# A change to a kernel

A Trainium2 kernel in raw Bass. Each change is traced through the code before it is run; then its result is given, and at the end why.

## The inputs

From the reference program:

~~~python
D_MODEL = 1024
BATCH = 1
SEQ = 512
DEPTH = 2
SSM_GROUP = 16
N_GROUPS = D_MODEL // SSM_GROUP
SSM_STATE = 64
N_HEADS = 16
HEAD_DIM = D_MODEL // N_HEADS
ATTN_DIM = N_HEADS * HEAD_DIM
D_FF = 4 * D_MODEL
Q_BLOCK = 128
N_A_LAYERS = DEPTH // 2
N_B_LAYERS = DEPTH - N_A_LAYERS
RMS_EPS = 1e-6
DT_MIN = 1e-3
DT_MAX = 1e-1
DEPTH_2 = 1
MEM_LEN = 256
DIFF_HEADS = 8
DIFF_HEAD_DIM = 64
DIFF_V_DIM = 2 * DIFF_HEAD_DIM
DIFF_QK_WIDTH = DIFF_HEADS * 2 * DIFF_HEAD_DIM
DIFF_WIDTH = DIFF_HEADS * DIFF_V_DIM
CONV_WIDTH = D_MODEL
CONV_K = 3
MEM_HEADS = 4
MEM_HEAD_DIM = 256
MEM_WIDTH = MEM_HEADS * MEM_HEAD_DIM
N_BRANCH = 3
D_FF_2 = 4 * D_MODEL
NORM_EPS = 1e-6
MASK_VALUE = -1e30
SPLIT_SIZES = (DIFF_QK_WIDTH, DIFF_QK_WIDTH, DIFF_WIDTH, 3 * CONV_WIDTH, MEM_WIDTH, N_BRANCH * D_MODEL)
SPLIT_POINTS = tuple(int(v) for v in np.cumsum(SPLIT_SIZES)[:-1])
PROJ_WIDTH = int(sum(SPLIT_SIZES))
_drawn_inputs = setup_inputs
def setup_inputs(seed=0):
    out = dict(first_inputs(seed))
    for name, value in second_inputs(seed + 1).items():
        if name != "x":
            out[name + "_2"] = value
    return out
def setup_inputs(seed=0):
    import zlib
    import numpy as np
    out = dict(_drawn_inputs(seed))
    spreads = {}
    factors = {'ssm_a_re': 64.0,
     'norm_mem_g_2': 8.0,
     'q_norm_g_2': 6.577,
     'k_norm_g_2': 6.163,
     'lam_k1_2': 2.997,
     'lam_q2_2': 24.141,
     'lam_k2_2': 64.0,
     'subln_g_2': 11.855,
     'mq_norm_g_2': 8.0,
     'mk_norm_g_2': 8.0,
     'norm_mlp_g_2': 3.802}
    for name, (base, spread) in spreads.items():
        noise = np.random.default_rng([zlib.crc32(name.encode()), seed]).standard_normal(out[name].shape)
        drawn = base * np.exp(spread * noise) if base else spread * noise
        out[name] = __import__('jax').numpy.asarray(drawn.astype(out[name].dtype))
    for name, factor in factors.items():
        out[name] = (out[name] * factor).astype(out[name].dtype)
    return out
~~~

## The kernel

This version passes the check below. Parts that the changes do not touch are left out, as marked.

~~~python
import math
from contextlib import ExitStack
import numpy as np
import concourse.bass as bass
from concourse import mybir
F32 = mybir.dt.float32
F32R = mybir.dt.float32r
ACT = mybir.ActivationFunctionType
ALU = mybir.AluOpType
AX = mybir.AxisListType
P = 128
D = 1024
L = 512
KC = D // P
TB = L // P
# ... lines 16 to 29 left out
HEADS = 16
HD = 64
# ... lines 32 to 35 left out
STAGES = [("glu", 16)]
# ... lines 37 to 44 left out
FIRST, COUNT, NSLAB = {}, dict(STAGES), 0
for _n, _c in STAGES:
    FIRST[_n] = NSLAB
# ... lines 48 to 51 left out
E_OFF = [P * n * (n + 1) // 2 for n in range(TB)]
PERS = [D, 256, 128]
LAM_INIT = 0.8 - 0.6 * math.exp(-0.3 * 0)
class Slab:
    def __init__(self, at, idx, it, body):
        self.at, self.idx, self.it, self.body = at, idx, it, body
    def done(self, d=0):
        n = self.at + d + 1
        return n if self.it is None else self.it * self.body + n
    def raw_full(self, d=0):
        n = 16 * ((self.at + d) // RAW + 1)
        return n if self.it is None else self.it * (16 * self.body // RAW) + n
    def chunk(self, per=1):
        n = self.idx // per
        return n if self.it is None else self.it * (self.body // per) + n
class Counts:
    def __init__(self):
        self.n, self.it, self.per = {}, None, {}
    def up(self, sem, by=1):
        self.n[sem] = self.n.get(sem, 0) + by
        return self.now(sem)
    def now(self, sem, d=0):
        n = self.n.get(sem, 0) + d
        return n if self.it is None or not self.per.get(sem) else self.it * self.per[sem] + n
def loop(eng, cnt, times, per):
    before = {s: cnt.n.get(s, 0) for s in per}
# ... lines 78 to 98 left out
def two_blocks(nc, a):
    ctx = ExitStack()
    base = 16512
    KB = 1024
    def at(name, off, shape, dt=F32):
        return nc.alloc_sbuf_tensor_at(name, [P] + list(shape), dt, offset=base + off)
    R = at("resid", 0, [KC, L])
    raw = at("w_raw", 16 * KB, [RAW, D])
    WH = at("w_hi", 32 * KB, [2, D], F32R)
    WL = at("w_lo", 40 * KB, [2, D], F32R)
    M = at("merged", 48 * KB, [KC, L])
    P1, P2, P3, P4 = (64 + 32 * i for i in range(4))
    XH, XL = at("x_hi", P1 * KB, [KC, L], F32R), at("x_lo", (P1 + 16) * KB, [KC, L], F32R)
    AH, AL = at("a_hi", P2 * KB, [KC, L], F32R), at("a_lo", (P2 + 16) * KB, [KC, L], F32R)
    QH, QL = at("q_hi", P3 * KB, [KC, L], F32R), at("q_lo", (P3 + 16) * KB, [KC, L], F32R)
# ... lines 114 to 126 stand in the diff
    D_E = [at(f"dif_e{i}", (48 + 5 * i) * KB, [NE]) for i in range(2)]
    D_PL, D_PH = at("dif_pl", 53 * KB, [NE], F32R), at("dif_ph", 58 * KB, [NE], F32R)
    CU, CY = at("conv_u", P4 * KB, [KC, L]), at("conv_y", (P4 + 16) * KB, [KC, L])
    XQ, XQG = at("x_sq", P2 * KB, [KC, L]), at("x_gain_sq", (P2 + 16) * KB, [KC, L])
    MX = at("mem_x", P2 * KB, [KC, ML])
    MXH, MXL = at("mem_xh", (P2 + 8) * KB, [KC, ML], F32R), at("mem_xl", (P2 + 16) * KB, [KC, ML], F32R)
    M_E = at("mem_e", (P2 + 8) * KB, [TB, ML])
# ... lines 134 to 144 left out
    S = ss("ssm_s", G * NK * 4, [G, NK])
# ... lines 146 to 176 left out
    T, T2, SQ, ACC, PSQ = (sm(n, [L]) for n in ("t", "t2", "sq", "acc", "psq"))
# ... lines 178 to 201 left out
    with ctx:
# ... lines 203 to 207 left out
        TRP = ctx.enter_context(nc.psum_tensor("tr", [P, 2 * 512], F32))
        TR = [TRP[:, 0:512], TRP[:, 512:1024], pb("tr2")]
# ... lines 210 to 219 left out
        def sem(name):
            return ctx.enter_context(nc.semaphore(name))
        s_raw = [sem(f"raw_full{i}") for i in range(RAW)]
        s_hi, s_lo = sem("w_hi_done"), sem("w_lo_done")
        s_used, s_evac = sem("slab_used"), sem("slab_evac")
        s_x, s_hid = sem("x_ready"), sem("hid_ready")
        s_t, s_h = sem("t_ready"), sem("h_ready")
        s_step, s_astep, s_pstep = sem("dve_step"), sem("act_step"), sem("pool_step")
        s_in = [sem(f"in{i}") for i in range(7)]
        s_out = sem("out_written")
        s_ss, s_ms, s_v, s_rt = sem("sumsq_ready"), sem("meansq_ready"), sem("var_ready"), sem("root_ready")
        s_sig, s_sq, s_tp = sem("sig_ready"), sem("square_ready"), sem("transposed")
# ... lines 232 to 237 stand in the diff
        s_k, s_kp, s_vk, s_vr, s_yk = (sem(n) for n in ("kernels_done", "kp_ready", "inflow_done", "inflow_read", "within_done"))
        s_mt = [sem(f"mt_full{i}") for i in range(2)]
        s_u, s_usq, s_usum = (sem(n) for n in ("u_ready", "u_squares", "u_sum"))
        s_pow, s_xt, s_kd = (sem(n) for n in ("powers_ready", "power_tables", "kp_d_added"))
        s_state, s_y2, s_z = (sem(n) for n in ("states_ready", "y2_done", "z_ready"))
        s_zd, s_zb = ([sem(f"{n}{i}") for i in range(ZP)] for n in ("z_dram", "zb_full"))
        s_mg = sem("merged_ready")
        s_memin = sem("mem_in")
        s_xq, s_xsum, s_xcomb = sem("x_squared"), sem("x_sums_ready"), sem("x_sums_combined")
        s_gfm, s_rnorm = sem("final_mix_ready"), sem("resid_normed")
# ... lines 248 to 257 left out
        def _(sp):
# ... lines 259 to 271 left out
            def z_load(h):
                sp.wait_ge(s_zd[h], 16 * CH)
                sp.dma_start(ZB[:, h * KC // ZP:(h + 1) * KC // ZP, :],
                             a["z"][h * D // ZP:(h + 1) * D // ZP].rearrange("(n p) t -> p n t", p=P)).then_inc(s_zb[h], 16)
# ... lines 276 to 284 left out
                with sp.Fori(first // RAW, last // RAW) as it:
                    for s in range(RAW):
                        sp.wait_ge(s_lo, it * RAW + (s + 1 - RAW))
                        load(s, it * RAW + s, s_raw[s])
# ... lines 289 to 295 stand in the diff
            loads(RAW, first)
            for n in range(first, last):
                sp.wait_ge(s_lo, n - RAW + 1)
                load(n % RAW, n, s_raw[n % RAW])
                pair, j = divmod(n - qkv0 - 6, 3)
                if 1 <= pair < HEADS // 2 and j < 2:
# ... lines 302 to 307 left out
                sp.wait_ge(s_evac, NSLAB - KC + n + 1)
                sp.dma_start(a["out"][:, n, :], R[:, n, :]).then_inc(s_out, 16)
            sp.wait_ge(s_out, 16 * KC)
# ... lines 311 to 317 stand in the diff
                    pe.wait_ge(s_evac, sl.done(-2))
                out = LIN[b][:, 0:cols]
# ... lines 320 to 326 stand in the diff
                    nc.tensor.matmul(out, WH[:, b, w], xl[:, k, 0:cols], start=False, stop=False)
                    last = nc.tensor.matmul(out, WL[:, b, w], xh[:, k, 0:cols], start=False, stop=(k == KC - 1))
                last.then_inc(s_used, 1)
            def mean_square(cols=L, wait=True):
                pe.wait_ge(s_ss, c.up(s_ss))
                nc.tensor.matmul(AUX[:, 0:cols], onesd[:], ACC[:, 0:cols], start=True, stop=True).then_inc(s_ms, 1)
# ... lines 333 to 405 left out
            def mlp(name):
                ready = chunks()
                hid0 = c.now(s_hid)
                buf = [(AH, AL), (QH, QL)]
                for part in ("up0", "up1", "down0", "up2", "down1", "up3", "down2", "down3"):
                    q = int(part[-1])
                    if part[:-1] == "up":
                        stage(f"{name}.{part}", XH, XL, L, ready, True)
                        ready = None
# ... lines 415 to 419 left out
            def to_keys(name, xh, xl, cols=L, blocks=TB):
# ... lines 421 to 426 left out
                for sl in slabs(pe, c, name, {s_x: 4}, peel=1):
                    def mid():
                        pe.wait_ge(s_evac, sl.done(-1))
                        turn((T, T2)[(sl.idx + 1) % 2], c.now(s_x, -1))
                    linear(sl, xh, xl, cols, mid if before else None)
                    before = sl
                    c.up(s_x)
                pe.wait_ge(s_evac, FIRST[name] + COUNT[name])
                turn(T2, c.now(s_x, -1))
# ... lines 436 to 449 stand in the diff
            def causal_transposes(E):
                for qb in (q for bank in BANKS for q in bank):
                    off = E_OFF[qb]
                    pe.wait_ge(s_p, c.up(s_p))
                    for kb in range(qb + 1):
                        bank, o, _ = prob_place(kb)
                        o += (qb - kb) * P
                        last = nc.tensor.transpose(TR[bank][:, o:o + P], E[:, off:off + P], ident[:])
                        off += P
                last.then_inc(s_tp, 1)
            def causal_values(out, vh, vl, ph, pl, cols):
                for kb in range(TB):
                    _, _, o = prob_place(kb)
                    n = L - kb * P
                    s = slice(o, o + n)
                    dst = out[:, kb * P:L]
                    nc.tensor.matmul(dst, vh[:, kb, cols], ph[:, s], start=(kb == 0), stop=False)
                    nc.tensor.matmul(dst, vh[:, kb, cols], pl[:, s], start=False, stop=False)
                    last = nc.tensor.matmul(dst, vl[:, kb, cols], ph[:, s], start=False, stop=(kb == TB - 1))
                last.then_inc(s_o, 1)
            def fox_scores(h):
# ... lines 471 to 485 stand in the diff
                if chunks_of[0] == 0:
                    pe.wait_ge(s_lo, sl.done())
                    pe.wait_ge(s_evac, sl.done(-2))
                b = sl.at % 2
                for k in chunks_of:
                    pe.wait_ge(s_x, X0 + 2 * (k + 1))
                    w = slice(k * P, (k + 1) * P)
                    nc.tensor.matmul(LIN[b][:], WH[:, b, w], QH[:, k, :], start=(k == 0), stop=False)
                    nc.tensor.matmul(LIN[b][:], WH[:, b, w], QL[:, k, :], start=False, stop=False)
# ... lines 495 to 533 stand in the diff
            for i in range(2, COUNT["fox_o"]):
                linear(Slab(FIRST["fox_o"] + i, i, None, 0), QH, QL)
            mlp("mlp2")
            def final_mean_squares():
                pe.wait_ge(s_xcomb, 1)
                nc.tensor.matmul(AUX[:], onesd[:], SQ[:], start=True, stop=True).then_inc(s_ms, 1)
                nc.tensor.matmul(TR[1][:], onesd[:], ACC[:], start=True, stop=True).then_inc(s_ms, 1)
            def head_norm(name, ones, xh, xl, cols=L, group=1, ready=None):
# ... lines 542 to 545 left out
                for i in range(COUNT[name]):
                    late = i == 1 and ready is not None
                    mid = None if i == 0 else final_mean_squares if late else (lambda: means(i - 1))
# ... lines 549 to 556 left out
            pe.wait_ge(s_x, c.now(s_x))
            def dif_scores(h, comp):
                rows = slice(HD * comp, HD * comp + HD)
# ... lines 560 to 570 left out
            pe.wait_ge(s_e, c.up(s_e, TB))
            dif_scores(0, 1)
            for h in range(DH):
                for i in range(2):
                    linear(Slab(FIRST["conv"] + 3 * h + i, 3 * h + i, None, 0), XH, XL)
                causal_transposes(D_E[0])
                pe.wait_ge(s_e, c.up(s_e, TB))
                if h + 1 < DH:
                    dif_scores(h + 1, 0)
                linear(Slab(FIRST["conv"] + 3 * h + 2, 3 * h + 2, None, 0), XH, XL)
                pe.wait_ge(s_pl, c.up(s_pl))
                causal_values(TR[0], VH2, VL2, D_PH, D_PL, slice(h * P, (h + 1) * P))
                if h + 1 < DH:
                    pe.wait_ge(s_e, c.up(s_e, TB))
                    dif_scores(h + 1, 1)
                pe.wait_ge(s_sq, c.up(s_sq))
                nc.tensor.matmul(AUX[:], onesd[:], SQ[:], start=True, stop=True).then_inc(s_ms, 1)
            c.up(s_x, 2 * DH)
            def mixed(name, xh, xl):
                for sl in slabs(pe, c, name, {}, peel=1):
                    if sl.idx % 2 == 0:
                        linear(sl, XH, XL)
                    else:
                        if sl.idx == 1:
                            pe.wait_ge(s_x, c.now(s_x))
# ... lines 596 to 605 left out
            def mem_scores(h):
                for qb in range(TB):
                    q = slice(qb * P, (qb + 1) * P)
                    for j in range(2):
                        ch = 2 * h + j
# ... lines 611 to 618 left out
            for h in range(MH):
                mem_gate(2 * h)
                pe.wait_ge(s_e, c.up(s_e, TB))
# ... lines 622 to 629 left out
                pe.wait_ge(s_pl, c.up(s_pl))
                if h >= 1:
                    pe.wait_ge(s_x, c.now(s_x, 2 * h))
                for j in range(2):
# ... lines 634 to 638 left out
                    last.then_inc(s_o, 1)
# ... lines 640 to 643 left out
        def _(act):
            c = Counts()
            def split_hi(sl):
                if sl.at + 2 >= NSLAB: return
                b, r = (sl.at + 2) % 2, (sl.at + 2) % RAW
                act.wait_ge(s_raw[r], sl.raw_full(2))
                if sl.at >= 0:
                    act.wait_ge(s_used, sl.done())
                nc.scalar.activation(WH[:, b, :], raw[:, r, :], ACT.Copy).then_inc(s_hi, 1)
            def f32(ap):
                return ap.bitcast(F32)
            def hi(dst, src, scale=1.0):
                nc.scalar.activation(dst, src, ACT.Copy, scale=scale).then_inc(s_h, 1)
            def root(y, ms, per=D, ready=s_ms):
                act.wait_ge(ready, c.up(ready))
# ... lines 659 to 661 left out
            def root_and_half_square(y, ms, t, per):
                root(y, ms, per)
                act.wait_ge(s_rt, c.now(s_rt))
                nc.scalar.activation(t, y, ACT.Square, scale=0.5 ** 0.5).then_inc(s_rt, 1)
# ... lines 666 to 713 left out
            def kernels(b):
# ... lines 715 to 717 left out
                for j in range(2):
                    nc.scalar.activation(KP[0:GC, b % 2, 4 * j:4 * j + 4, CH - 1:, :].rearrange("p g j c -> p g (j c)"),
                                         SC[j][0:GC, :].rearrange("p (g n) -> p g n", g=4), ACT.Copy).then_inc(s_kp, 1)
# ... lines 721 to 746 left out
            def row(t, n):
                return t[:, bass.ds(n, 1), :].rearrange("p a t -> p (a t)") if not isinstance(n, int) else t[:, n, :]
# ... lines 749 to 761 left out
            def mlp(name, next_gain, squares=False):
                root(RB[:], AUX[:])
                buf = (AH, QH)
                for part in ("up0", "up1", "down0", "up2", "down1", "up3", "down2", "down3"):
                    q = int(part[-1])
                    up = part[:-1] == "up"
                    for sl in slabs(act, c, f"{name}.{part}", {s_t: 4} if up else {}):
# ... lines 769 to 772 left out
                        elif q == QUARTERS - 1 and next_gain:
# ... lines 774 to 777 left out
                            if squares:
                                nc.scalar.activation(row(XQ, n), row(R, n), ACT.Square).then_inc(s_xq, 1)
                                nc.scalar.activation(row(XQG, n), row(R, n), ACT.Square, scale=gain("final", n)).then_inc(s_xq, 1)
            mlp("mlp1", (("mix1", XH), ("kv", AH)))
            def keys(name, dst, blocks=TB):
                for sl in slabs(act, c, name, {s_tp: 4}):
                    split_hi(sl)
                    act.wait_ge(s_tp, c.up(s_tp))
                    hi(dst[:, 0:blocks, bass.ds(sl.chunk() * P, P)], TR[0][:, 0:blocks * P].rearrange("p (b d) -> p b d", b=blocks))
            root(RB[:], AUX[:])
            split_hi(Slab(FIRST["fox_f"], 0, None, 0))
            act.dma_start(lamv[:], a["lamv"]).then_inc(s_in[3], 16)
# ... lines 790 to 815 stand in the diff
                    for qb in bank:
                        nc.scalar.activation(E[:, E_OFF[qb]:E_OFF[qb] + (qb + 1) * P], CS[qb], ACT.Exp, bias=mx[:, comp, qb:qb + 1],
                                             accum_out=sums[:, comp, qb:qb + 1]).then_inc(s_e, 1)
            def causal_hi(dst):
# ... lines 820 to 854 stand in the diff
                    split_hi(sl)
                    act.wait_ge(s_evac, sl.done())
                    hi(row(XH, sl.chunk()), row(R, sl.chunk()), gain(g, sl.chunk()))
# ... lines 858 to 866 left out
            def head_norm(name, dst, bufs, cols=L, group=1, per=D):
# ... lines 868 to 871 left out
                for i in range(COUNT[name]):
                    sl = Slab(FIRST[name] + i, i, None, 0)
                    act.wait_ge(s_evac, sl.done())
                    nc.scalar.activation(SQ[:, 0:cols], bufs[i % len(bufs)][:, 0:cols], ACT.Square).then_inc(s_sq, 1)
# ... lines 876 to 891 left out
            for h in range(DH):
# ... lines 893 to 904 left out
                act.wait_ge(s_o, c.up(s_o))
                nc.scalar.activation(T[:], TR[0][:], ACT.Copy).then_inc(s_oh, 1)
                nc.scalar.activation(SQ[:], TR[0][:], ACT.Square).then_inc(s_sq, 1)
                root_and_half_square(ACC[:], AUX[:], T2[:], 2 * HD)
            dif_out(DH - 1)
            def mixed(name, b):
                for sl in slabs(act, c, name, {s_mg: 2}):
                    split_hi(sl)
                    if sl.idx % 2 == 0:
                        act.wait_ge(s_evac, sl.done())
                        nc.scalar.activation(SQ[:], T[:], ACT.Sigmoid, bias=gain(b, sl.chunk(2))).then_inc(s_sig, 1)
                    else:
                        c.up(s_mg)
            act.wait_ge(s_evac, FIRST["conv"] + COUNT["conv"])
            act.wait_ge(s_o, c.now(s_o))
# ... lines 920 to 957 left out
        def _(dve):
            c = Counts()
            TT, STT, TS = nc.vector.tensor_tensor, nc.vector.scalar_tensor_tensor, nc.vector.tensor_scalar
            def after(ins):
                ins.then_inc(s_step, 1)
                dve.wait_ge(s_step, c.up(s_step))
            def f32(ap):
                return ap.bitcast(F32)
            def split_lo(sl):
                if sl.at + 2 >= NSLAB: return
                b, r = (sl.at + 2) % 2, (sl.at + 2) % RAW
                dve.wait_ge(s_hi, sl.done(2))
                TT(WL[:, b, :], raw[:, r, :], f32(WH[:, b, :]), ALU.subtract).then_inc(s_lo, 1)
            def lo(dst, src, h, ready, scale=1.0):
                dve.wait_ge(s_h, c.up(s_h))
                STT(out=dst, in0=src, scalar=scale, in1=f32(h), op0=ALU.mult, op1=ALU.subtract).then_inc(ready, 1)
                c.up(ready)
            def row(t, n):
                return t[:, bass.ds(n, 1), :].rearrange("p a t -> p (a t)") if not isinstance(n, int) else t[:, n, :]
# ... lines 977 to 1118 left out
            for sl in slabs(dve, c, "glu", {s_sig: 2, s_t: 2, s_h: 2, s_x: 2}, peel=1):
# ... lines 1120 to 1124 left out
                else:
# ... lines 1126 to 1128 left out
                    TT(T[:], VAL[:], SQ[:], ALU.mult).then_inc(s_evac, 1)
                    dve.wait_ge(s_evac, sl.done())
                    TT(row(R, n), row(R, n), T[:], ALU.add).then_inc(s_t, 1)
# ... lines 1132 to 1134 left out
            def mlp(name, next_gain):
                inv_rms(RB[:], AUX[:])
                hid = ((AH, AL), (QH, QL))
                for part in ("up0", "up1", "down0", "up2", "down1", "up3", "down2", "down3"):
# ... lines 1139 to 1141 left out
                    for sl in slabs(dve, c, f"{name}.{part}", {s_t: 4, s_h: 4, s_hid: 4} if up else {s_h: 4 * len(next_gain), s_x: 4 * len(next_gain)} if last else {}):
                        dve.wait_ge(s_used, sl.done())
                        n = sl.chunk()
                        if up:
                            TT(T[:], LIN[sl.at % 2][:], RB[:], ALU.mult).then_inc(s_evac, 1)
                            dve.wait_ge(s_evac, sl.done())
                            STT(out=T2[:], in0=T[:], scalar=0.0, in1=T[:], op0=ALU.max, op1=ALU.mult).then_inc(s_t, 1)
# ... lines 1149 to 1152 left out
                        else:
                            dve.wait_ge(s_evac, sl.done(-1))
                            TT(row(R, n), row(R, n), LIN[sl.at % 2][:], ALU.add).then_inc(s_evac, 1)
# ... lines 1156 to 1160 left out
                dve.wait_ge(s_evac, FIRST[name + ".down3"] + KC)
            mlp("mlp1", (("mix1", XH, XL), ("kv", AH, AL)))
            def keys(name, rb, h, l, cols=L, blocks=TB):
                for sl in slabs(dve, c, name, {s_h: 4, s_x: 4}):
                    dve.wait_ge(s_used, sl.done())
                    TT((T, T2)[sl.idx % 2][:, 0:cols], LIN[sl.at % 2][:, 0:cols], rb, ALU.mult).then_inc(s_evac, 1)
                    split_lo(sl)
# ... lines 1168 to 1181 stand in the diff
                dve.wait_ge(s_vt, c.now(s_vt))
                TT(T2[:], LIN[sl.at % 2][:], RB[:], ALU.mult).then_inc(s_evac, 1)
                split_lo(sl)
            f_slab = Slab(FIRST["fox_f"], 0, None, 0)
            hd = slice(0, HEADS)
            dve.wait_ge(s_used, f_slab.done())
            TT(FZ[hd, :], LIN[f_slab.at % 2][hd, :], RB[hd, :], ALU.mult).then_inc(s_evac, 1)
            split_lo(f_slab)
# ... lines 1190 to 1209 stand in the diff
                    for qb in bank:
                        i = nc.vector.tensor_reduce(mx[:, comp, qb:qb + 1], CS[qb], axis=AX.X, op=ALU.max, negate=True)
                    i.then_inc(s_mx, 1)
            def causal_lo(h, l):
                for bank, n in ((0, L), (1, L), (2, 2 * P)):
                    dve.wait_ge(s_ph, c.up(s_ph))
# ... lines 1216 to 1253 stand in the diff
                    n = sl.chunk()
                    dve.wait_ge(s_used, sl.done())
                    TT(row(R, n), row(R, n), LIN[sl.at % 2][:], ALU.add).then_inc(s_evac, 1)
                    split_lo(sl)
                    dve.wait_ge(s_evac, sl.done())
                    lo(row(XL, n), row(R, n), row(XH, n), s_x, gain(g, n))
# ... lines 1260 to 1270 left out
            for n in ("mq0", "mq1", "mk0", "mk1"):
                scale = -(2 * P / D) ** 0.5 * ((2 * P) ** -0.5 if n[1] == "q" else 1.0)
# ... lines 1273 to 1282 left out
            STT(out=SQ[:], in0=ACC[:], scalar=EPS, in1=PSQ[:], op0=ALU.mult, op1=ALU.add).then_inc(s_xcomb, 1)
            inv_root(RB[:], AUX[:], T2[:], EPS * EPS)
            resid_root = c.up(s_rt)
            def norm_resid(n):
                STT(out=R[:, n, :], in0=R[:, n, :], scalar=gain("final", n), in1=PSQ[:], op0=ALU.mult, op1=ALU.mult).then_inc(s_rnorm, 1)
            def head_norm(name, rb, gs, h, l, bufs, cols=L, group=1, per=D):
# ... lines 1289 to 1291 left out
                for i in range(COUNT[name]):
# ... lines 1293 to 1304 left out
                    for j in range(group):
                        s = bufs[(i - group + 1 + j) % len(bufs)][:, 0:cols]
                        STT(out=s, in0=s, scalar=col[gs[j]], in1=ACC[:, 0:cols], op0=ALU.mult, op1=ALU.mult).then_inc(s_t, 1)
# ... lines 1308 to 1314 left out
            def dif_probs():
                dve.wait_ge(s_e, c.up(s_e, 2 * TB))
                after(nc.vector.reciprocal(rs[:], sums[:]))
                after(TS(rs[:, 1, :], rs[:, 1, :], nlam[:], None, ALU.mult))
                for qb in (q for bank in BANKS for q in bank):
                    s = slice(E_OFF[qb], E_OFF[qb] + (qb + 1) * P)
                    after(TS(D_E[0][:, s], D_E[0][:, s], rs[:, 0, qb:qb + 1], None, ALU.mult))
                    STT(out=D_E[0][:, s], in0=D_E[1][:, s], scalar=rs[:, 1, qb:qb + 1], in1=D_E[0][:, s],
                        op0=ALU.mult, op1=ALU.add).then_inc(s_p, 1)
            def dif_norm():
                minus_inv_rms(ACC[:], AUX[:], L, 2 * HD)
                dve.wait_ge(s_oh, c.up(s_oh))
                STT(out=T[:], in0=T[:], scalar=col["sub"], in1=ACC[:], op0=ALU.mult, op1=ALU.mult).then_inc(s_t, 1)
# ... lines 1328 to 1407 left out
            for h in range(MH):
# ... lines 1409 to 1420 left out
                for j in range(2):
                    dve.wait_ge(s_oh, c.up(s_oh))
                    TT(QL[:, 2 * h + j, :], MO[j][:], f32(QH[:, 2 * h + j, :]), ALU.subtract).then_inc(s_x, 1)
                    c.up(s_x)
            for n in range(KC):
# ... lines 1426 to 1428 left out
                if n:
                    dve.wait_ge(s_mg, c.now(s_mg))
# ... lines 1431 to 1433 left out
                TT(M[:, n, :], M[:, n, :], T2[:], ALU.add).then_inc(s_mg, 1)
# ... lines 1435 to 1441 left out
        def _(pool):
            c = Counts()
            g_ = nc.gpsimd
            def after(ins):
                ins.then_inc(s_pstep, 1)
                pool.wait_ge(s_pstep, c.up(s_pstep))
# ... lines 1448 to 1473 left out
            for b in range(BATCHES):
# ... lines 1475 to 1482 left out
                g_.tensor_tensor(clb, clb, TC[:], ALU.add).then_inc(s_cl, 1)
# ... lines 1484 to 1486 left out
            for b in range(BATCHES):
                pool.wait_ge(s_kp, 2 * (b + 1))
                lag0 = KP[0:GC, b % 2, :, CH - 1, :]
                g_.tensor_tensor(lag0, lag0, DK[0:GC, b * GB:(b + 1) * GB, :], ALU.add).then_inc(s_kd, 1)
# ... lines 1491 to 1499 left out
            pool.sem_inc(s_ss, 1)
            def residual_squares(stage):
                for n in range(KC):
# ... lines 1503 to 1512 stand in the diff
            residual_squares("fox_o")
            for n in range(1, KC):
                pool.wait_ge(s_xq, 2 * (n + 1))
                for total, squares in ((PSQ, XQG), (ACC, XQ)):
                    after(g_.tensor_tensor(total[:], squares[:, 0, :] if n == 1 else total[:], squares[:, n, :], ALU.add))
# ... lines 1518 to 1524 left out
def kernel(**inputs):
# ... lines 1526 to 1529 left out
    def cols(w):
        return w.reshape(KC, P, -1, P).transpose(2, 1, 0, 3).reshape(-1, P, D)
    def weave(*parts):
        return np.stack(parts, axis=1).reshape(-1, P, D)
    def mlp(w1, w2):
        up, down = cols(w1), [cols(w2[q * D:(q + 1) * D]) for q in range(QUARTERS)]
# ... lines 1536 to 1538 left out
    kvf = x["w_kvf"]
    forget = np.zeros((D, P), np.float32)
    forget[:, 0:HEADS] = kvf[:, 2 * D:]
    win = cols(x["w_in_2"][0])
# ... lines 1543 to 1549 stand in the diff
           part[9], cols(x["w_mem_o_2"][0]), cols(x["w_o_2"][0])]
        + mlp(x["w_mlp_in_2"][0], x["w_mlp_out_2"][0]))
    assert w.shape[0] == NSLAB
    def feat(v):
        return v.reshape(KC, P).T
# ... lines 1555 to 1594 left out
~~~

## The check

Each version is built for the chip and then run in the instruction-level simulator with its race detector on. The run must end, and the outputs must be finite and agree with the reference within bounds. A version can fail by a data race, a semaphore race, a deadlock, NaN or inf, wrong values, a read of memory that it has not written, or a refusal by the build. The simulator fills memory that was never written with NaN and refuses most reads of bytes that still belong to an earlier tile.

## Change 1, to the kernel above

~~~diff
--- before.py
+++ after.py
@@ -114,13 +114,13 @@
     KH, KL = at("k_hi", P4 * KB, [KC, L], F32R), at("k_lo", (P4 + 16) * KB, [KC, L], F32R)
     VH2, VL2 = at("v2_hi", P2 * KB, [TB, D], F32R), at("v2_lo", (P2 + 16) * KB, [TB, D], F32R)
     NE = TB * (TB + 1) // 2 * P
-    FVH, FVL = at("fox_vh", (P4 + 8) * KB, [2, TB, P], F32R), at("fox_vl", (P4 + 12) * KB, [2, TB, P], F32R)
-    F_E = at("fox_e", (P4 + 16) * KB, [NE])
+    FV = at("fox_v", (P4 + 8) * KB, [2, TB, 2, P], F32R)
+    F_E = [at("fox_e0", (P4 + 16) * KB, [NE]), at("fox_e1", (P4 + 2) * KB, [NE])]
     F_PH, F_PL = at("fox_ph", (P4 + 21) * KB, [NE], F32R), at("fox_pl", (P4 + 26) * KB, [NE], F32R)
-    FQH, FQL = at("fox_qh", 48 * KB, [2, L], F32R), at("fox_ql", 52 * KB, [2, L], F32R)
-    FKH, FKL = at("fox_kh", 56 * KB, [2, L], F32R), at("fox_kl", 60 * KB, [2, L], F32R)
-    FNH, FNL = at("f_nh", P4 * KB, [L], F32R), at("f_nl", (P4 + 2) * KB, [L], F32R)
-    FPH, FPL = at("f_ph", (P4 + 4) * KB, [L], F32R), at("f_pl", (P4 + 6) * KB, [L], F32R)
+    FQA, FQB = at("fox_qa", 48 * KB, [2, L], F32R), at("fox_qb", 52 * KB, [2, L], F32R)
+    FKA, FKB = at("fox_ka", 56 * KB, [2, L], F32R), at("fox_kb", 60 * KB, [2, L], F32R)
+    FROWS = at("f_rows", P4 * KB, [L], F32R)
+    FNH, FNL, FPH, FPL = (FROWS[32 * i:32 * i + HEADS, :] for i in range(4))
     HALF = [slice(par * HD, par * HD + HD) for par in range(2)]
     FROW = [HD, 0]
     FZ, FS, FT, ONES16 = (at(n, (P3 + 24 + 2 * i) * KB, [L]) for i, n in enumerate(("f_z", "f_s", "f_t", "f_one")))
@@ -232,6 +232,7 @@
         s_const = sem("consts_ready")
         s_pad, s_rows, s_frow = sem("fox_padded"), sem("f_rows"), [sem(f"f_ready{par}") for par in range(2)]
         s_qk, s_vt = sem("fox_qk_ready"), sem("fox_v_ready")
+        s_dup, s_fold, s_sum = sem("fox_copies"), sem("fox_folded"), sem("fox_summed")
         s_sc, s_mx, s_e, s_p = sem("scores_done"), sem("max_ready"), sem("exp_ready"), sem("probs_ready")
         s_ph, s_pl, s_o, s_oh = sem("probs_hi"), sem("probs_lo"), sem("attn_out"), sem("attn_hi")
         s_tab, s_b0, s_cl, s_wt, s_wtt, s_wi = (sem(n) for n in ("tables_ready", "b0_ready", "cl_ready", "wt_ready", "wt_transposed", "wi_ready"))
@@ -289,7 +290,7 @@
             def forget_rows(pair, par):
                 h, f = 2 * pair + par, FROW[par]
                 sp.wait_ge(s_sc, 3 * (h - 1))
-                for r, (dst, src) in enumerate(((FQH, FPH), (FQH, FPL), (FKH, FNH), (FKH, FNL))):
+                for r, (dst, src) in enumerate(((FQB, FPH), (FQB, FPL), (FKB, FNH), (FKB, FNL))):
                     sp.dma_start(dst[f + r:f + r + 1, par, :].bitcast(F32), src[h:h + 1, :].bitcast(F32)).then_inc(s_frow[par], 16)
             qkv0 = FIRST["fox_qkv"]
             first, last = (qkv0 + 6) // RAW * RAW, -(-(qkv0 + 30) // RAW) * RAW
@@ -311,7 +312,7 @@
         @block.tensor
         def _(pe):
             c = Counts()
-            def linear(sl, xh, xl, cols=L, mid=None, ready=None):
+            def linear(sl, xh, xl, cols=L, mid=None, ready=None, mid_at=3):
                 b = (sl.at) % 2
                 pe.wait_ge(s_lo, sl.done())
                 if sl.at >= 2:
@@ -320,7 +321,7 @@
                 for k in range(KC):
                     if ready is not None:
                         pe.wait_ge(s_x, ready(k))
-                    if k == 3 and mid is not None:
+                    if k == mid_at and mid is not None:
                         mid()
                     w = slice(k * P, (k + 1) * P)
                     nc.tensor.matmul(out, WH[:, b, w], xh[:, k, 0:cols], start=(k == 0), stop=False)
@@ -436,14 +437,13 @@
             stage("fox_f", AH, AL, L, chunks(2 * KC, 2), True)
             def prob_place(kb):
                 return [(0, 0, 0), (1, 0, L), (2, 0, 2 * L), (1, 3 * P, L + 3 * P)][kb]
-            def causal_scores(qh, ql, kh, kl, rows):
+            def causal_scores(par):
                 for qb in (q for bank in BANKS for q in bank):
                     n = (qb + 1) * P
                     out = CS[qb]
                     q = slice(qb * P, (qb + 1) * P)
-                    nc.tensor.matmul(out, qh[rows, q], kh[rows, 0:n], start=True, stop=False)
-                    nc.tensor.matmul(out, qh[rows, q], kl[rows, 0:n], start=False, stop=False)
-                    nc.tensor.matmul(out, ql[rows, q], kh[rows, 0:n], start=False, stop=False)
+                    nc.tensor.matmul(out, FQA[:, par, q], FKA[:, par, 0:n], start=True, stop=False)
+                    nc.tensor.matmul(out, FQB[:, par, q], FKB[:, par, 0:n], start=False, stop=False)
                     last = nc.tensor.matmul(CS[qb][:, qb * P:n], identr[:], maskr[:], start=False, stop=True)
                     if qb != 2:
                         last.then_inc(s_sc, 1)
@@ -471,15 +471,28 @@
                 pair, par = h // 2, h % 2
                 pe.wait_ge(s_frow[par], 16 * 4 * (pair + 1))
                 pe.wait_ge(s_qk, 4 * pair + 3 + par)
-                causal_scores(FQH[:, par, :], FQL[:, par, :], FKH[:, par, :], FKL[:, par, :], slice(0, P))
+                pe.wait_ge(s_dup, 4 * pair + 3 + par)
+                causal_scores(par)
             def values_turn():
                 for b in range(TB):
                     last = nc.tensor.transpose(TR[1][:, b * P:(b + 1) * P], T2[:, b * P:(b + 1) * P], ident[:])
                 last.then_inc(s_tp, 1)
             qkv = [Slab(FIRST["fox_qkv"] + i, i, None, 0) for i in range(COUNT["fox_qkv"])]
-            def probs_out(pair):
+            def probs_out(pair, par):
+                out = TR[0]
+                def product(kb, low):
+                    _, _, o = prob_place(kb)
+                    n, v = slice(o, o + L - kb * P), FV[:, pair % 2, kb, par, :]
+                    if low:
+                        return nc.tensor.matmul(out[0:HD, kb * P:L], v[:, 0:HD], F_PL[:, n], start=False, stop=False)
+                    return nc.tensor.matmul(out[:, kb * P:L], v, F_PH[:, n], start=(kb == 0), stop=(kb == TB - 1))
+                pe.wait_ge(s_ph, c.up(s_ph, 3))
+                for kb in range(TB - 1):
+                    product(kb, False)
                 pe.wait_ge(s_pl, c.up(s_pl))
-                causal_values(TR[0], FVH[:, pair % 2], FVL[:, pair % 2], F_PH, F_PL, slice(0, P))
+                for kb in range(TB):
+                    product(kb, True)
+                product(TB - 1, False).then_inc(s_o, 1)
             X0 = c.now(s_x)
             early = [Slab(FIRST["fox_o"] + i, i, None, 0) for i in range(2)]
             def fox_o_part(sl, chunks_of):
@@ -495,39 +508,40 @@
                     last = nc.tensor.matmul(LIN[b][:], WL[:, b, w], QH[:, k, :], start=False, stop=(k == KC - 1))
                 if chunks_of[-1] == KC - 1:
                     last.then_inc(s_used, 1)
-            linear(qkv[0], AH, AL)
-            linear(qkv[1], XH, XL)
+            linear(qkv[0], XH, XL)
+            linear(qkv[1], AH, AL)
             linear(qkv[2], AH, AL)
             fox_scores(0)
-            pe.wait_ge(s_evac, qkv[0].done())
+            pe.wait_ge(s_evac, qkv[2].done())
             values_turn()
             for pair in range(HEADS // 2):
                 more = pair + 1 < HEADS // 2
                 nxt = qkv[3 * pair + 3:3 * pair + 6]
                 if more:
-                    linear(nxt[0], AH, AL)
+                    linear(nxt[0], XH, XL)
                 else:
                     fox_o_part(early[0], range(KC - 1))
-                pe.wait_ge(s_x, X0 + 2 * pair)
-                pe.wait_ge(s_vt, pair + 1)
-                causal_transposes(F_E)
                 pe.wait_ge(s_e, c.up(s_e, TB))
                 fox_scores(2 * pair + 1)
-                probs_out(pair)
+                pe.wait_ge(s_sum, 2 * pair)
+                pe.wait_ge(s_vt, pair + 1)
+                causal_transposes(F_E[0])
                 if more:
-                    linear(nxt[1], XH, XL)
+                    linear(nxt[1], AH, AL, mid=lambda: probs_out(pair, 0), mid_at=5)
                 else:
-                    fox_o_part(early[1], range(KC - 1))
-                pe.wait_ge(s_x, X0 + 2 * pair + 1)
-                causal_transposes(F_E)
+                    fox_o_part(early[1], range(5))
+                    probs_out(pair, 0)
+                    fox_o_part(early[1], range(5, KC - 1))
+                pe.wait_ge(s_sum, 2 * pair + 1)
+                causal_transposes(F_E[1])
                 if more:
                     linear(nxt[2], AH, AL)
-                probs_out(pair)
+                probs_out(pair, 1)
                 pe.wait_ge(s_e, c.up(s_e, TB))
                 if more:
-                    pe.wait_ge(s_evac, nxt[0].done())
+                    fox_scores(2 * pair + 2)
+                    pe.wait_ge(s_evac, nxt[2].done())
                     values_turn()
-                    fox_scores(2 * pair + 2)
             c.up(s_x, HEADS)
             for sl in early:
                 fox_o_part(sl, range(KC - 1, KC))
@@ -790,26 +804,31 @@
             hd = slice(0, HEADS)
             def fox_slab(j):
                 return Slab(FIRST["fox_qkv"] + j, j, None, 0)
-            def fox_hi(j, dst):
+            def fox_q_hi(j):
                 act.wait_ge(s_evac, fox_slab(j).done())
                 for par in range(2):
-                    hi(dst[HALF[par], par, :], T[HALF[par], :])
-            split_hi(fox_slab(0))
+                    hi(FQB[HALF[par], par, :], T[HALF[par], :])
+                    nc.scalar.activation(FQA[HALF[par], par, :], T[HALF[par], :], ACT.Copy).then_inc(s_dup, 1)
+            def fox_k_hi(j):
+                act.wait_ge(s_evac, fox_slab(j).done())
+                for par in range(2):
+                    hi(FKA[HALF[par], par, :], T[HALF[par], :])
+                    nc.scalar.activation(FKA[HALF[1 - par], par, :], T[HALF[par], :], ACT.Copy).then_inc(s_dup, 1)
             act.wait_ge(s_v, c.up(s_v))
             nc.scalar.activation(FT[hd, :], FS[hd, :], ACT.Exp, scale=-1.0).then_inc(s_rt, 1)
             c.up(s_rt)
             act.wait_ge(s_v, c.up(s_v))
             nc.scalar.activation(FT[hd, :], FT[hd, :], ACT.Ln).then_inc(s_rt, 1)
             c.up(s_rt)
+            split_hi(fox_slab(0))
             act.wait_ge(s_pad, 1)
-            split_hi(fox_slab(1))
-            fox_hi(1, FQH)
             act.wait_ge(s_rows, 1)
             def forget_rows(par):
                 f = FROW[par]
-                for r, (dst, src) in enumerate(((FQH, FPH), (FQH, FPL), (FKH, FNH), (FKH, FNL))):
+                for r, (dst, src) in enumerate(((FQB, FPH), (FQB, FPL), (FKB, FNH), (FKB, FNL))):
                     act.dma_start(dst[f + r:f + r + 1, par, :].bitcast(F32), src[par:par + 1, :].bitcast(F32)).then_inc(s_frow[par], 16)
-            forget_rows(0)
+            for par in range(2):
+                forget_rows(par)
             def causal_exps(E, comp=0):
                 for bank in BANKS:
                     act.wait_ge(s_mx, c.up(s_mx))
@@ -820,35 +839,42 @@
                 act.wait_ge(s_tp, c.up(s_tp))
                 for bank, n in ((0, L), (1, L), (2, 2 * P)):
                     nc.scalar.activation(dst[:, bank * L:bank * L + n], TR[bank][:, 0:n], ACT.Copy).then_inc(s_ph, 1)
+            FOLD = (SQ, PSQ)
+            def fox_fold(par):
+                act.wait_ge(s_o, c.up(s_o))
+                nc.scalar.activation(FOLD[par][0:HD, :], TR[0][HD:P, :], ACT.Copy).then_inc(s_fold, 1)
             def fox_out(par, ch):
-                rows = slice(HD * par, HD * par + HD)
-                act.wait_ge(s_o, c.up(s_o))
-                nc.scalar.activation(row(QH[rows], ch), TR[0][rows, :], ACT.Copy).then_inc(s_oh, 1)
+                act.wait_ge(s_sum, 2 * ch + par + 1)
+                nc.scalar.activation(QH[HALF[par], ch, :], ACC[HALF[par], :], ACT.Copy).then_inc(s_oh, 1)
             def fox_v_hi(par):
                 act.wait_ge(s_tp, c.up(s_tp))
-                hi(FVH[:, par].rearrange("p b d -> p (b d)"), TR[1][:])
-            fox_hi(2, FKH)
+                hi(FV[:, par].rearrange("p b h e -> p (b h) e")[:, :, 0:HD], TR[1][:].rearrange("p (n d) -> p n d", d=HD))
+            fox_q_hi(0)
+            split_hi(fox_slab(1))
+            fox_k_hi(1)
             split_hi(fox_slab(2))
-            forget_rows(1)
-            causal_exps(F_E)
+            causal_exps(F_E[0])
             fox_v_hi(0)
             for pair in range(HEADS // 2):
                 more, j = pair + 1 < HEADS // 2, 3 * pair + 3
                 if more:
                     split_hi(fox_slab(j))
+                causal_exps(F_E[1])
                 causal_hi(F_PH)
-                causal_exps(F_E)
+                fox_fold(0)
+                if more:
+                    fox_q_hi(j)
+                    split_hi(fox_slab(j + 1))
+                causal_hi(F_PH)
+                if more:
+                    fox_k_hi(j + 1)
                 fox_out(0, pair)
                 if more:
-                    split_hi(fox_slab(j + 1))
-                    fox_hi(j + 1, FQH)
-                causal_hi(F_PH)
-                if more:
-                    fox_hi(j + 2, FKH)
                     split_hi(fox_slab(j + 2))
+                fox_fold(1)
                 fox_out(1, pair)
                 if more:
-                    causal_exps(F_E)
+                    causal_exps(F_E[0])
                     fox_v_hi((pair + 1) % 2)
             def residual_hi(name, g):
                 for sl in slabs(act, c, name, {}):
@@ -1168,14 +1194,22 @@
                     s = bass.ds(sl.chunk() * P, P)
                     lo(l[:, 0:blocks, s], TR[0][:, 0:cols].rearrange("p (b d) -> p b d", b=blocks), h[:, 0:blocks, s], s_x)
             inv_rms(RB[:], AUX[:])
-            def fox_split(j, scale, h, l):
+            def fox_evac(j, scale):
                 sl = Slab(FIRST["fox_qkv"] + j, j, None, 0)
                 dve.wait_ge(s_used, sl.done())
                 dve.wait_ge(s_qk, c.now(s_qk))
+                dve.wait_ge(s_dup, c.now(s_dup))
                 STT(out=T[:], in0=LIN[sl.at % 2][:], scalar=scale, in1=RB[:], op0=ALU.mult, op1=ALU.mult).then_inc(s_evac, 1)
+            def fox_q_lo():
                 for par in range(2):
-                    lo(l[HALF[par], par, :], T[HALF[par], :], h[HALF[par], par, :], s_qk)
-                split_lo(sl)
+                    lo(FQA[HALF[1 - par], par, :], T[HALF[par], :], FQB[HALF[par], par, :], s_qk)
+                c.up(s_dup, 2)
+            def fox_k_lo():
+                for par in range(2):
+                    lo(FKB[HALF[par], par, :], T[HALF[par], :], FKA[HALF[par], par, :], s_qk)
+                c.up(s_dup, 2)
+            def fox_weights(j):
+                split_lo(Slab(FIRST["fox_qkv"] + j, j, None, 0))
             def fox_value(j):
                 sl = Slab(FIRST["fox_qkv"] + j, j, None, 0)
                 dve.wait_ge(s_used, sl.done())
@@ -1190,20 +1224,24 @@
             dve.wait_ge(s_evac, f_slab.done())
             after(TS(FZ[hd, :], FZ[hd, :], COLT[hd, 0:1], None, ALU.add))
             STT(out=FS[hd, :], in0=FZ[hd, :], scalar=-1.0, in1=FZ[hd, :], op0=ALU.mult, op1=ALU.max).then_inc(s_v, 1)
-            fox_value(0)
+            nc.vector.memset(ONES16[hd, :], 1.0)
             dve.wait_ge(s_rt, c.up(s_rt))
             TS(FT[hd, :], FT[hd, :], 1.0, None, ALU.add).then_inc(s_v, 1)
-            nc.vector.memset(ONES16[hd, :], 1.0)
             dve.wait_ge(s_rt, c.up(s_rt))
-            fox_split(1, HD ** -0.5, FQH, FQL)
             after(STT(out=FS[hd, :], in0=FZ[hd, :], scalar=0.0, in1=FT[hd, :], op0=ALU.min, op1=ALU.subtract))
             after(nc.vector.tensor_tensor_scan(out=FT[hd, :], data0=ONES16[hd, :], data1=FS[hd, :], initial=0.0,
                                                op0=ALU.mult, op1=ALU.subtract))
-            after(nc.vector.tensor_copy(FNH[hd, :], FT[hd, :]))
-            after(TT(FNL[hd, :], FT[hd, :], f32(FNH[hd, :]), ALU.subtract))
-            TS(FPH[hd, :], f32(FNH[hd, :]), -1.0, None, ALU.mult)
-            TS(FPL[hd, :], f32(FNL[hd, :]), -1.0, None, ALU.mult).then_inc(s_rows, 1)
-            fox_split(2, 1.0, FKH, FKL)
+            after(nc.vector.tensor_copy(FNH, FT[hd, :]))
+            after(TT(FNL, FT[hd, :], f32(FNH), ALU.subtract))
+            TS(FPH, f32(FNH), -1.0, None, ALU.mult)
+            TS(FPL, f32(FNL), -1.0, None, ALU.mult).then_inc(s_rows, 1)
+            fox_evac(0, HD ** -0.5)
+            fox_q_lo()
+            fox_weights(0)
+            fox_evac(1, 1.0)
+            fox_k_lo()
+            fox_weights(1)
+            fox_value(2)
             def causal_max(comp=0):
                 for bank in BANKS:
                     dve.wait_ge(s_sc, c.up(s_sc))
@@ -1216,38 +1254,52 @@
                     s = slice(bank * L, bank * L + n)
                     i = TT(l[:, s], TR[bank][:, 0:n], f32(h[:, s]), ALU.subtract)
                 i.then_inc(s_pl, 1)
-            def fox_probs():
+            def fox_probs(E):
                 dve.wait_ge(s_e, c.up(s_e, TB))
                 after(nc.vector.reciprocal(rs[:, 0, :], sums[:, 0, :]))
                 for qb in (q for bank in BANKS for q in bank):
-                    e = F_E[:, E_OFF[qb]:E_OFF[qb] + (qb + 1) * P]
+                    e = E[:, E_OFF[qb]:E_OFF[qb] + (qb + 1) * P]
                     TS(e, e, rs[:, 0, qb:qb + 1], None, ALU.mult).then_inc(s_p, 1)
+            FOLD = (SQ, PSQ)
+            def fox_sum(par):
+                dve.wait_ge(s_fold, c.up(s_fold))
+                dve.wait_ge(s_x, c.now(s_x))
+                TT(ACC[HALF[par], :], TR[0][0:HD, :], FOLD[par][0:HD, :], ALU.add).then_inc(s_sum, 1)
             def fox_out(par, ch):
-                rows = slice(HD * par, HD * par + HD)
                 dve.wait_ge(s_oh, c.up(s_oh))
-                TT(row(QL[rows], ch), TR[0][rows, :], f32(row(QH[rows], ch)), ALU.subtract).then_inc(s_x, 1)
+                TT(QL[HALF[par], ch, :], ACC[HALF[par], :], f32(QH[HALF[par], ch, :]), ALU.subtract).then_inc(s_x, 1)
                 c.up(s_x)
             def fox_v_lo(par):
-                lo(FVL[:, par].rearrange("p b d -> p (b d)"), TR[1][:], FVH[:, par].rearrange("p b d -> p (b d)"), s_vt)
+                v = FV[:, par].rearrange("p b h e -> p (b h) e")
+                lo(v[:, :, HD:P], TR[1][:].rearrange("p (n d) -> p n d", d=HD), v[:, :, 0:HD], s_vt)
             causal_max()
             fox_v_lo(0)
             for pair in range(HEADS // 2):
                 more, j = pair + 1 < HEADS // 2, 3 * pair + 3
-                fox_probs()
+                fox_probs(F_E[0])
                 if more:
-                    fox_value(j)
+                    fox_evac(j, HD ** -0.5)
+                causal_max()
+                if more:
+                    fox_weights(j)
                 causal_lo(F_PH, F_PL)
-                causal_max()
-                fox_out(0, pair)
-                fox_probs()
+                fox_probs(F_E[1])
+                fox_sum(0)
                 if more:
-                    fox_split(j + 1, HD ** -0.5, FQH, FQL)
+                    fox_q_lo()
+                    fox_evac(j + 1, 1.0)
+                    fox_weights(j + 1)
                 causal_lo(F_PH, F_PL)
                 if more:
-                    fox_split(j + 2, 1.0, FKH, FKL)
+                    fox_k_lo()
+                fox_out(0, pair)
+                if more:
+                    fox_value(j + 2)
+                fox_sum(1)
+                if more:
+                    causal_max()
                 fox_out(1, pair)
                 if more:
-                    causal_max()
                     fox_v_lo((pair + 1) % 2)
             def residual(name, g):
                 for sl in slabs(dve, c, name, {s_h: 4, s_x: 4}):
@@ -1503,10 +1555,10 @@
                     pool.wait_ge(s_evac, FIRST[stage] + n + 1)
                     square_sum(R[:, n, :], n)
                 pool.sem_inc(s_ss, 1)
-            for t in (FQH, FQL, FKH, FKL):
+            for t in (FQB, FKB):
                 after(g_.memset(t[:].bitcast(F32), 0.0))
             for par in range(2):
-                for t in (FQH, FKH):
+                for t in (FQB, FKB):
                     after(g_.memset(t[FROW[par]:FROW[par] + 4, par, :].bitcast(F32), 1.0))
             pool.sem_inc(s_pad, 1)
             residual_squares("mlp1.down3")
@@ -1543,7 +1595,7 @@
     part = [win[i * KC:(i + 1) * KC] for i in range(10)]
     w = np.concatenate(
         [weave(glu[0:KC], glu[KC:])] + mlp(x["mlp_w1"][0], x["mlp_w2"][0])
-        + [cols(forget), weave(cols(kvf[:, D:2 * D]), cols(x["attn_wq"][0]), cols(kvf[:, 0:D])), cols(x["attn_wo"][0])]
+        + [cols(forget), weave(cols(x["attn_wq"][0]), cols(kvf[:, 0:D]), cols(kvf[:, D:2 * D])), cols(x["attn_wo"][0])]
         + mlp(x["mlp_w1"][1], x["mlp_w2"][1])
         + [part[0], part[1], part[2], weave(part[3], part[5], part[4]), weave(part[7], cols(x["w_attn_o_2"][0])),
            weave(part[8], cols(x["w_conv_o_2"][0])), cols(x["w_mem_kv_2"][0]), part[6],
~~~

### Trace

1. Hunks in diff order.
 - Buffers: `FV` at P4+8 KiB replaces `FVH`/`FVL`. `F_E` becomes two tensors. `FQA/FQB/FKA/FKB` replace hi/lo pairs. `FROWS` packs the four forget rows at partitions 0, 32, 64, 96.
 - Semaphores: `s_dup`, `s_fold`, `s_sum` are added.
 - SP: `forget_rows` targets `FQB`/`FKB`.
 - PE: `linear` gains `mid_at`; `causal_scores(par)` uses two stacked products; `probs_out(pair, par)` is rewritten on `TR[0]`; the pair loop is reordered.
 - ACT: `fox_q_hi`, `fox_k_hi`, `fox_fold`, `fox_out`, `fox_v_hi` and the loop order.
 - DVE: `fox_evac`, `fox_q_lo`, `fox_k_lo`, `fox_weights`, `fox_sum`, `fox_out` and the loop order.
 - Pool: memsets cover `FQB` and `FKB` only.
 - Host: the qkv weave becomes q, k, v.

2. Space. Relative to P4: `FROWS` takes 0 to 2 KiB. `NE` = 10 * 128 = 1280 floats = 5 KiB, so `F_E[1]` takes 2 to 7. `FV` is 2*4*2*128*4 = 8 KiB, 8 to 16. `F_E[0]` takes 16 to 21, `F_PH` 21 to 26, `F_PL` 26 to 31. The regions do not overlap.

3. Are `FQA` and `FKA` fully written although the memset was dropped? For par 0, `FQA` rows 0:64 come from ACT (`s_dup`) and rows 64:128 from `fox_q_lo`. `FKA` rows 0:64 come from `hi` and 64:128 from the second activation. Par 1 mirrors this. `fox_scores(0)` waits `s_qk` >= 3 and `s_dup` >= 3: q par 0, q par 1, k par 0, in that order. Every row has a writer before its read.

4. Is the score sum still right? `FQA.FKA` gives qh.kh + ql.kh. `FQB.FKB` gives qh.kl plus the forget rows. For par 0, f = 64: rows 64 and 65 of `FQB` are FPH and FPL against ones in `FKB`; rows 66 and 67 are ones against FNH and FNL. The other rows of that half are zeros from Pool. The value matches the old form.

5. Operand legality on DVE. `lo(FQA[HALF[1 - par]...], T[HALF[par]], FQB[HALF[par]...])` reads two SBUF inputs starting on one partition; only the output moves. `FNL` comes from `FT` and `FNH`, both at partition 0. `fox_sum` has one PSUM input at partition 0 and one SBUF input at 0. The Trainium skill's VectorE page warns about two SBUF inputs starting in different quadrants; none of these does.

6. Value layout. `FV[..., 0:64]` holds hi and `64:128` holds lo, so a product with `F_PH` puts vh.ph in rows 0:64 and vl.ph in rows 64:128. The low product adds vh.pl into 0:64. `fox_fold` copies rows 64:128 and `fox_sum` adds. The first product, kb = 0, has `start=True` over all 512 columns and all 128 rows, so later products accumulate. Values are consistent.

7. Start-up by hand. PE runs qkv[0], [1], [2]. ACT splits slab 0, waits `s_pad` and `s_rows`, issues row DMAs, then waits `s_evac` of slab 0. DVE posts `s_rows` before `fox_evac(0)`. `fox_weights(0)` needs `s_hi`, posted by `split_hi(fox_slab(0))` after `s_used`. `fox_evac(1)` follows, waiting `s_qk` 2 and `s_dup` 2. ACT `split_hi(fox_slab(2))` precedes `causal_exps(F_E[0])`; DVE `fox_value(2)` precedes `causal_max`. No cycle appears.

8. Pair 0, first half. PE: `linear(nxt[0])`, `s_e` >= 4, `fox_scores(1)`, then `causal_transposes(F_E[0])`, which writes `TR[0]`, `TR[1]`, `TR[2]` and increments `s_tp`. ACT: `causal_exps(F_E[1])`, then `causal_hi(F_PH)`, which reads banks 0, 1, 2 and increments `s_ph` to 1, 2, 3. DVE: `fox_probs(F_E[0])`, `fox_evac(3)`, `causal_max`, `fox_weights(3)`, `causal_lo`. The chain advances without a cycle.

9. `causal_lo` for bank 0 waits `s_ph` >= 1 and executes `TT(l[:, s], TR[bank][:, 0:n], f32(h[:, s]), ALU.subtract)` with n = 512, so it reads all of `TR[0]`. Only the last of the three instructions carries an increment: `i.then_inc(s_pl, 1)`.

10. `probs_out(0, 0)` sets `out = TR[0]`, executes `pe.wait_ge(s_ph, c.up(s_ph, 3))`, and then runs `product(kb, False)` for kb 0, 1, 2. The wait `pe.wait_ge(s_pl, c.up(s_pl))` comes only after these. The first of them writes `out[:, 0:512]`, the whole of `TR[0]`, with `start=True`. Is anything else ordering this write after the DVE read of `TR[0]` in step 9?

11. Candidates. `s_ph` = 3 means ACT has finished its three copies; ACT waits `s_tp` once before them and nothing from `causal_lo`. The enclosing `linear(nxt[1])` waits `s_lo` for a slab whose low half came from `split_lo` two slabs earlier, that is slab 2 in `fox_value(2)`, before the loop. Its `s_evac` wait, `sl.done(-2)`, names slab 2, also earlier. The `s_e`, `s_sum`, `s_vt` and `s_p` waits precede the transposes. None is incremented at or after the bank 0 subtraction, so no edge exists.

12. Could timing alone hide it? DVE reaches `causal_lo` after `causal_max` and after `fox_weights(3)`, which needs `s_hi`. ACT may finish all three banks while DVE is still at or before bank 0. The old code waited `s_pl` before its first value product, and that wait covered exactly this read. Separately, the Trainium skill's PSUM page says a TensorE write and a VectorE read of one bank and quadrant at once raise a collision, and that such readers mostly get wrong data.

13. Second half: `probs_out(0, 1)` repeats the pattern after `linear(nxt[2])`, against the second `causal_lo(F_PH, F_PL)`. The last pair does the same between the `fox_o_part` calls. So all 16 heads have the unordered pair.

14. Remaining places. `fox_fold` follows `s_o`, and the next transposes into `TR[0]` wait `s_sum`, so the fold and sum reads are protected. `F_PH` is rewritten by the second `causal_hi` only after ACT passed `s_o` in `fox_fold(0)`. `T` is guarded by `s_qk` and `s_dup` in `fox_evac`. SP row writes for head 2 wait `s_sc` >= 3, after head 0's scores. These close.

15. Weighing. Layout, arithmetic and wait counts hold, and no deadlock is visible. The hoisted high products write `TR[0]` after only `s_ph`, while DVE's subtraction from `TR[0]` is ordered only by `s_pl`. That gap exists on every schedule from the first head, so the race detector is expected to report PE against DVE on that bank before any comparison of values.

Verdict before the run: it fails with a data race (chance of passing: 5 in 100).

### Result

The version failed with a data race.

~~~text
PsumBankConflict: PSUM bank conflict (core 0): PE WRITE(tr) and the earlier DVE READ(tr) both use PSUM bank 5, partitions 0-31, and nothing orders them: the earlier instruction is DVE instruction #541 and engine PE is only synchronized with DVE instructions through #539.
Prior Instruction I-14955 : DVE TensorTensor wait:S[probs_hi]>=1 out=[dt.float32r@fox_pl_68_set:[[1280, 128], [1, 512]]] in=[dt.float32@tr_set:[[1024, 128], [1, 512]], dt.float32@fox_ph_67_set:[[1280, 128], [1, 512]]] op=AluOpType.subtract 
Current Instruction I-2445 :  PE Matmult wait:S[probs_hi]>=3 out=[dt.float32@tr_set:[[1024, 128], [1, 512]]] in=[dt.float32r@fox_ph_67_set:[[1280, 128], [1, 512]], dt.float32r@fox_v_64_set:[[2048, 128], [1, 128]]] start_tensor_calc=True stop_tensor_calc=False tile_size=(128, 128) tile_position=(0, 0) 
~~~

## Trying a fix

Steps 9 to 11 found this fault: DVE #541, I-14955, is `causal_lo` reading bank 0 of `tr`; I-2445 is the first high product of `probs_out`, waiting only `s_ph` >= 3, while PE knows DVE through #539. PE needs completion of that subtraction alone, so the high products stay ahead of `s_pl`.

~~~diff
--- before.py
+++ after.py
@@ -234,4 +234,5 @@
         s_qk, s_vt = sem("fox_qk_ready"), sem("fox_v_ready")
         s_dup, s_fold, s_sum = sem("fox_copies"), sem("fox_folded"), sem("fox_summed")
+        s_tr0 = sem("tr0_read")
         s_sc, s_mx, s_e, s_p = sem("scores_done"), sem("max_ready"), sem("exp_ready"), sem("probs_ready")
         s_ph, s_pl, s_o, s_oh = sem("probs_hi"), sem("probs_lo"), sem("attn_out"), sem("attn_hi")
@@ -488,4 +489,5 @@
                     return nc.tensor.matmul(out[:, kb * P:L], v, F_PH[:, n], start=(kb == 0), stop=(kb == TB - 1))
                 pe.wait_ge(s_ph, c.up(s_ph, 3))
+                pe.wait_ge(s_tr0, c.up(s_tr0))
                 for kb in range(TB - 1):
                     product(kb, False)
@@ -1254,4 +1256,6 @@
                     s = slice(bank * L, bank * L + n)
                     i = TT(l[:, s], TR[bank][:, 0:n], f32(h[:, s]), ALU.subtract)
+                    if bank == 0:
+                        i.then_inc(s_tr0, 1)
                 i.then_inc(s_pl, 1)
             def fox_probs(E):
~~~

Each `causal_lo` raises `s_tr0` once, and each `probs_out` waits for one more, so the k-th product group follows the k-th bank 0 read in all 16 heads. Banks 1 and 2 are not written there. DVE needs nothing from those products to reach the subtraction, so no cycle forms. Later increments from the differential heads go unwaited, after every counted one. The remaining risk is a second fault in the reordered fox loop or left-out lines. Chance of passing: 83 in 100.

The patched version passed the check.

The run confirms that PE's wait for the bank 0 subtraction, through `s_tr0`, orders the pair in the simulator; the patched version was not run on a chip. The patch cures the fault with no more order than that read needs. It gives up only the start of the high products before that read and keeps the first three of them ahead of `s_pl`; the fourth, `product(TB - 1, False)`, still follows `s_pl`, as in change 1, so the try's words that the high products stay ahead hold for those three. Waiting for `s_pl` before the first product would also order the pair, but would give up the early start.

## Why change 1 failed

The rule, from the code and the message, is that a later write on another engine is ordered behind a read only where it waits, directly or through other engines, for an increment made at or after that read. Before the change `probs_out` waited for `s_pl` ahead of every product, and that wait covered the read. By the Trainium skill's PSUM page a TensorE write meeting a VectorE read in one bank and quadrant raises an error and mostly gives the reader wrong data, so a chip would be harmed where the two overlap (not run).

The trace in hindsight. The forecast before the first run was right, for the right cause. Steps 9 to 11 decided it and hold, with the check that the `s_lo` and `s_evac` waits inside `linear(nxt[1])` reach back only to slab 2. The failing run stopped at the first head; the other heads of step 13 were not reached by it. The patched version supports the closures of steps 2 to 8 and 14 in the simulator: layout, operands, start-up order and the `s_sum` guard stand there unchanged.

To carry over. When a matmul into a PSUM bank is moved ahead of a wait, list every other engine that may still read or write that bank and check that a remaining wait covers each one. A completion count from one reader, here ACT, says nothing about a second, here DVE, unless the first had waited, directly or through other engines, for an increment made at or after the second's access.
